# A change to a kernel

A Trainium2 kernel in raw Bass. Each change is traced through the code before it is run; then its result is given, and at the end why.

## The inputs

From the reference program:

~~~python
D_MODEL = 1024
BATCH = 1
SEQ = 1024
DEPTH = 2
N_META = 16
A_HEADS = 8
HEAD_DIM = 64
A_WIDTH = A_HEADS * HEAD_DIM
KV_RANK = 256
IDX_HEADS = 4
IDX_DIM = 64
TOPK_MAX = 256
Q_BLOCK = 128
ROPE_THETA = 500000.0
ROT_DIM = HEAD_DIM // 4
B_HEADS = 8
B_HEAD_DIM = 64
B_WIDTH = B_HEADS * B_HEAD_DIM
DECAY_LORA = 64
AAA_LORA = 64
MV_LORA = 32
GATE_LORA = 160
GN_EPS = 64e-5
FFN_HIDDEN = 4 * D_MODEL
NORM_EPS = 1e-6
A_COLS = A_WIDTH + KV_RANK + IDX_HEADS * IDX_DIM + IDX_DIM + IDX_HEADS
B_COLS = 3 * B_WIDTH + DECAY_LORA + AAA_LORA + GATE_LORA
IN_COLS = A_COLS + B_COLS
kernel_name = "hymba_dsa_rwkv7_hybrid_trunk"
~~~

The reference program's inputs, by name, type and shape:

~~~text
x: float32 [1, 1024, 1024]
meta_tokens: float32 [16, 1024]
norm_mix_pre: float32 [2, 1024]
norm_mix_post: float32 [2, 1024]
norm_ffn_pre: float32 [2, 1024]
norm_ffn_post: float32 [2, 1024]
w_in: float32 [2, 1024, 2916]
mu_shift: float32 [2, 1824]
kv_norm: float32 [2, 256]
w_uk: float32 [2, 256, 64]
w_uv: float32 [2, 256, 64]
idx_k_norm_g: float32 [2, 64]
idx_k_norm_b: float32 [2, 64]
time_w0: float32 [2, 512]
time_w2: float32 [2, 64, 512]
time_a0: float32 [2, 512]
time_a2: float32 [2, 64, 512]
time_g2: float32 [2, 160, 512]
time_k_k: float32 [2, 512]
time_k_a: float32 [2, 512]
time_r_k: float32 [2, 512]
ln_x_w: float32 [2, 512]
ln_x_b: float32 [2, 512]
w_in_vmix: float32 [1, 1024, 32]
mu_vmix: float32 [1, 32]
time_v0: float32 [1, 512]
time_v2: float32 [1, 32, 512]
w_o: float32 [2, 1024, 1024]
w_up: float32 [2, 1024, 4096]
w_down: float32 [2, 4096, 1024]
~~~

## The kernel

This version passes the check below. Parts that the changes do not touch are left out, as marked.

~~~python
from contextlib import ExitStack, contextmanager
import numpy as np
import concourse.bass as bass
from concourse import mybir
F32 = mybir.dt.float32
I32 = mybir.dt.int32
U8 = mybir.dt.uint8
ALU = mybir.AluOpType
ACT = mybir.ActivationFunctionType
P = 128
D = 1024
KT = D // P
SEQ, META = 1024, 16
T = SEQ + META
DEPTH = 2
SLICES, SW = 3, 348
W = SLICES * SW
CH = 64
NCH = -(-T // CH)
ZW = NCH * CH
HEAD = 64
# ... lines 22 to 25 left out
QB = 128
# ... lines 27 to 33 left out
DECAY = float(np.exp(-0.5))
LEVELS = 6
Z_MISC, Z_KI, Z_QI, Z_C, Z_Q, Z_R, Z_K, Z_V, Z_LORA, Z_XG = 0, 1, 2, 4, 6, 10, 14, 18, 22, 23
# ... lines 37 to 45 left out
CONSTS = dict(ident=P, ones=P, blockmean=P, rot=P, causal=P, strict=P, inv0=P, inv0t=P,
              levels=(LEVELS - 1) * P, incl=CH, nincl=CH, reset=ZW, bits=31, eps=2)
# ... lines 48 to 57 left out
U0, Z0 = 0, KT * W
SC0 = Z0 + NZ * ZW
# ... lines 60 to 64 left out
X_S0 = U0
X_Y0 = Z0 + Z_Q * ZW
X_A0 = Z0 + Z_QI * ZW
X_KK0 = SC0
MIX0 = Z0 + Z_R * ZW
# ... lines 70 to 73 left out
SM0 = VAL0 + NQB * HEAD
PT0 = SM0 + 3 * W
OSB0 = PT0 + 2 * NQB * P
ATT0 = OSB0 + 4 * P
assert ATT0 + 4 * P <= Z0
def chunk_buffers():
# ... lines 80 to 87 stand in the diff
        at[name] = space[0]
        space[0] += n
    return at
CB = chunk_buffers()
def constants():
    c = np.zeros((P, NC_), np.float32)
    def put(name, a):
        c[:, CCOL[name]:CCOL[name] + a.shape[1]] = a
    i = np.arange(P)
    row, col = np.meshgrid(i, i, indexing="ij")
    same = (row // CH) == (col // CH)
    s, t = row % CH, col % CH
    put("ident", (row == col))
    put("ones", np.ones((P, P)))
    put("blockmean", same / HEAD)
    rot = np.zeros((P, P), np.float32)
    for h in (0, HEAD):
# ... lines 105 to 109 left out
    put("strict", same & (s < t))
    put("inv0", -1.0 * (same & (t % 2 == 0) & (s == t + 1)))
    put("inv0t", -1.0 * (same & (s % 2 == 0) & (t == s + 1)))
# ... lines 113 to 115 left out
    incl = ((i % CH)[:, None] <= j[None])
# ... lines 117 to 128 left out
class Tally:
    def __init__(self, eng, sems, **credit):
        self.eng, self.sems, self.n, self.i, self.per = eng, sems, dict(credit), None, {}
    def value(self, name, more=0):
        n = self.n[name] + more
        return self.i * self.per.get(name, 0) + n if self.i is not None and self.per.get(name, 0) else n
    def next(self, name, more=1):
        self.n[name] = self.n.get(name, 0) + more
        return self.value(name)
    def skip(self, name, more):
        self.n[name] = self.n.get(name, 0) + more
    @contextmanager
    def loop(self, times, **per):
        start = dict(self.n)
        with self.eng.Fori(0, times) as i:
            self.i, self.per = i, per
            for name in per:
                self.n.setdefault(name, 0)
            yield i
            self.i, self.per = None, {}
        for name, n in self.n.items():
            was = start.get(name, 0)
            assert n - was == per.get(name, 0), (name, n - was, per.get(name, 0))
            self.n[name] = was + times * (n - was)
def trunk(nc, h_in, units, small, params, consts, rope, out):
    with ExitStack() as ctx:
# ... lines 155 to 165 left out
        ps = ctx.enter_context(nc.psum_tensor("ps", [P, 8, 512], F32))
# ... lines 167 to 169 left out
        names = (
            "dve_done", "act_done",
# ... lines 172 to 174 left out
            "tile_out", "z_ready",
            "sq_ready", "sq_used", "root_ready", "u_ready", "h_ready", "mix_ready", "hid_ready", "down_out",
            "rot_in", "rot_ready", "var_ready", "wi_ready", "wi_out", "c_ready",
            "idx_in", "logit_ready", "relu_ready", "relu_used",
# ... lines 179 to 185 stand in the diff
        landed = [ctx.enter_context(nc.semaphore(f"unit_landed{k}")) for k in range(RING)]
        block = ctx.enter_context(nc.Block())
        def tile(base, k=0, n=W, stride=W):
            return arena[:, base + k * stride:base + k * stride + n]
        def four(base, n, stride=ZW):
            return arena[:, base:base + 4 * stride].rearrange("p (g n) -> p g n", n=stride)[:, :, 0:n]
        def z(j, n=W):
            return tile(Z0, j, n, ZW)
# ... lines 194 to 197 left out
        def const(name):
            return cst[:, CCOL[name]:CCOL[name] + CONSTS[name]]
# ... lines 200 to 204 left out
        def cb(name, n):
            at = CB[name]
            return arena[:, at:at + n] if at < ARENA else ax("cos", at - ARENA, n)
        def cb4(name, n=P):
            return cb(name, 4 * n).rearrange("p (g n) -> p g n", g=4)
        def bank4(b, n=P, c0=0):
            return ps[:, b, c0:c0 + 4 * n].rearrange("p (g n) -> p g n", g=4)
        def over4(ap):
            return ap.unsqueeze(1).broadcast_to([P, 4, ap.shape[1]])
        ident = const("ident")
# ... lines 215 to 246 left out
        def _(sp):
            for k in range(RING):
                sp.dma_start(ring[:, k * D:(k + 1) * D], units[k]).then_inc(landed[k], 16)
            with sp.Fori(1, DEPTH * UNITS // RING) as i:
                for k in range(RING):
                    sp.wait_ge(S["unit_done"], i * RING + (k + 1 - RING))
                    sp.dma_start(ring[:, k * D:(k + 1) * D],
                                 units[bass.ds(i * RING + k, 1)].rearrange("a p n -> (a p) n")).then_inc(landed[k], 16)
        @block.gpsimd
        def _(pool):
# ... lines 257 to 303 left out
        def _(pe):
            w = Tally(pe, S)
            mm = nc.tensor.matmul
            def project(count, rhs, first, group=1):
                tiles_in = max(2, RING // group)
                visits = tiles_in * group // RING
                with w.loop(count // tiles_in, tile_out=tiles_in) as i:
                    for j in range(tiles_in):
                        pe.wait_ge(S["tile_out"], w.next("tile_out"))
                        b = SLICES * (j % 2)
                        for g in range(group):
                            u = j * group + g
                            pe.wait_ge(landed[u % RING], i * (16 * visits) + 16 * ((first + u) // RING + 1))
                            for k in range(KT):
                                for s in range(SLICES):
                                    ins = mm(ps[:, b + s, 0:SW],
# ... lines 320 to 322 left out
                            ins.then_inc(S["unit_done"], 1)
            def norm_sums(count, sq):
                for k in range(count):
                    pe.wait_ge(S["sq_ready"], w.next("sq_ready"))
                    for s in range(SLICES):
                        ins = mm(ps[:, s, 0:SW], const("ones"), sq[k % 2][:, slice_(s)],
                                 start=(k == 0), stop=(k == count - 1))
                    ins.then_inc(S["sq_used"], 1)
            def one(lhs, src, b, wait, done):
                pe.wait_ge(S[wait], w.next(wait))
                for s in range(SLICES):
                    ins = mm(ps[:, b + s, 0:SW], lhs, src[:, slice_(s)], start=True, stop=True)
                ins.then_inc(S[done], 1)
# ... lines 336 to 341 stand in the diff
                norm_sums(KT, sq_at)
                pe.wait_ge(S["u_ready"], w.next("u_ready"))
                project(NZA, lambda k: tile(U0, k), base)
                pe.wait_ge(S["small_in"], 32 * (l + 1))
                pe.wait_ge(S["tile_out"], w.value("tile_out", 2))
                norm_sums(2, zsq)
                one(const("blockmean"), z(Z_KI), 0, "rot_in", "rot_ready")
                one(const("blockmean"), z(20), SLICES, "rot_in", "var_ready")
                rotate([z(Z_KI), z(Z_QI), z(Z_QI + 1)])
                for b in range(NQB):
                    n = rows(b)
                    ins = nc.tensor.transpose(ps[0:n, 6, 4 * b:4 * b + 4], z(Z_MISC)[64:68, b * QB:b * QB + n],
                                              ident[64:68, 64:68])
                ins.then_inc(S["wi_ready"], 1)
                pe.wait_ge(S["idx_in"], w.next("idx_in"))
                for j, (b, k0, kn, h) in enumerate(logits):
                    pe.wait_ge(S["relu_ready"], w.next("relu_ready"))
                    r, n = HEAD * (h % 2), rows(b)
                    mm(ps[0:n, j % 4, 0:kn], z(Z_QI + h // 2)[r:r + HEAD, b * QB:b * QB + n],
                       z(Z_KI)[r:r + HEAD, k0:k0 + kn], start=True, stop=True).then_inc(S["logit_ready"], 1)
                pe.wait_ge(S["relu_ready"], w.value("relu_ready", 4))
                project(NZ - NZA, lambda k: tile(U0, k), base + NZA)
                pe.wait_ge(S["tile_out"], w.value("tile_out", 2))
# ... lines 365 to 368 left out
                for b in range(NQB):
                    n = rows(b)
                    for k in range(2):
                        ins = mm(ps[0:n, 3 + b // 8, (b % 8) * HEAD:(b % 8 + 1) * HEAD],
                                 z(Z_C + k)[:, b * QB:b * QB + n], ax("uv", k * HEAD, HEAD),
                                 start=(k == 0), stop=(k == 1))
                ins.then_inc(S["kv_ready"], 1)
                rotate([key] + [z(Z_Q + j) for j in range(4)])
                pe.wait_ge(S["attn_in"], w.next("attn_in"))
                for u in range(len(jobs) + 2):
                    if u < len(jobs):
# ... lines 380 to 382 left out
                        for k0 in range(0, SEL_W[b], 512):
                            kn = min(512, SEL_W[b] - k0)
                            c = (u % 2) * SLICES * 512 + k0
                            ins = mm(flat[0:n, c:c + kn], z(Z_Q + h // 2)[r:r + HEAD, b * QB:b * QB + n],
                                     key[r:r + HEAD, k0:k0 + kn], start=True, stop=True)
                        ins.then_inc(S["score_ready"], 1)
                    if 1 <= u <= len(jobs):
# ... lines 390 to 392 left out
                        for k0, kc in turns(b):
                            pe.wait_ge(S["pt_out"], w.next("pt_out"))
                            for kb in range(k0, k0 + kc):
                                kn = rows(kb)
                                ins = nc.tensor.transpose(ps[0:kn, 6, (kb - k0) * P:(kb - k0) * P + n],
                                                          sm[(u - 1) % 3][0:n, kb * P:kb * P + kn], ident[0:n, 0:n])
                            ins.then_inc(S["pt_ready"], 1)
                    if u >= 2:
# ... lines 401 to 406 left out
                        for kb in range(b + 1):
                            kn = rows(kb)
                            ins = mm(ps[0:n, 7, h * HEAD:(h + 1) * HEAD], pt[u % 2][0:kn, kb, 0:n], val[0:kn, kb, :],
                                     start=(kb == 0), stop=(kb == b))
                        if h == 7:
                            ins.then_inc(S["pv_ready"], 1)
                            pe.wait_ge(S["osb_ready"], w.next("osb_ready"))
                            for g in range(4):
                                ins = nc.tensor.transpose(ps[:, 7, g * P:g * P + n], osb[0:n, g * P:(g + 1) * P],
                                                          ident[0:n, 0:n])
                            ins.then_inc(S["att_turned"], 1)
# ... lines 418 to 420 left out
                def lora(a, x):
# ... lines 422 to 424 left out
                    for s in range(SLICES):
                        ins = mm(ps[:, b + s, 0:SW], a, x[:, slice_(s)], start=True, stop=True)
                    ins.then_inc(S["lora_ready"], 1)
                    njob += 1
                for g in range(4):
                    c = slice(g * P, (g + 1) * P)
# ... lines 431 to 433 left out
                    for g in range(4):
                        lora(ax("g2b")[32:64, g * P:(g + 1) * P], z(Z_MISC)[32:64])
                pe.wait_ge(S["lora_out"], w.value("lora_out", 2))
                for g in range(4):
# ... lines 438 to 496 stand in the diff
                    one(const("blockmean"), tile(X_S0, 0), SLICES, "post_in", "var_ready")
                    one(const("blockmean"), tile(X_S0, 2), 0, "post_in", "post_ready")
                    for s in range(SLICES):
                        mm(ps[:, 3 + s, 0:SW], ax("g2a")[:, c], z(Z_XG)[:, slice_(s)], start=True, stop=False)
                        ins = mm(ps[:, 3 + s, 0:SW], ax("g2b")[0:32, c], z(Z_MISC)[0:32, slice_(s)],
                                 start=False, stop=True)
                    ins.then_inc(S["post_ready"], 1)
                pe.wait_ge(S["mix_ready"], w.next("mix_ready"))
                pe.wait_ge(S["att_in"], 16 * (l + 1))
                project(KT, lambda k: tile(X_A0, k, W, ZW) if k < 4 else yv(k - 4), base + NZ)
# ... lines 507 to 513 left out
        @block.scalar
        def _(act):
            w = Tally(act, S)
            go = nc.scalar.activation
            nc.scalar.sem_inc(S["tile_out"], 2)
            nc.scalar.sem_inc(S["relu_ready"], 4)
            nc.scalar.sem_inc(S["pt_out"], 1)
            nc.scalar.sem_inc(S["lora_out"], 2)
            for name, n in (("tile_out", 2), ("relu_ready", 4), ("pt_out", 1), ("lora_out", 2)):
                w.skip(name, n)
            def squares(count, src, sq, n):
                for k in range(count):
                    act.wait_ge(S["sq_used"], w.next("sq_used"))
                    go(sq[k % 2], src(k), ACT.Square).then_inc(S["sq_ready"], 1)
                act.wait_ge(S["sq_used"], w.value("sq_used", 2))
                go(thirds(rstd), banks(0), ACT.Sqrt, bias=eps_norm, scale=1.0 / n).then_inc(S["root_ready"], 1)
            def copies(count, dst, func=ACT.Copy, group=1):
                with w.loop(count // 2, unit_done=2 * group, tile_out=2) as i:
                    for j in range(2):
                        act.wait_ge(S["unit_done"], w.next("unit_done", group))
                        go(thirds(dst(i * 2 + j)), banks(SLICES * j), func).then_inc(S["tile_out"], 1)
                        w.skip("tile_out", 1)
            def z_copies(count):
                with w.loop(count // 2, unit_done=2, tile_out=2, z_ready=2):
                    for j in range(2):
                        act.wait_ge(S["unit_done"], w.next("unit_done"))
# ... lines 540 to 545 stand in the diff
                    act.wait_ge(S["h_loaded"], w.next("h_loaded", 16 * KT))
                else:
                    act.wait_ge(S["h_ready"], w.next("h_ready"))
                squares(KT, h_at, sq_at, D)
                z_copies(NZA)
                act.wait_ge(S["z_ready"], w.value("z_ready", 1))
                squares(2, lambda k: z(Z_C + k), zsq, KV)
                act.wait_ge(S["var_ready"], w.next("var_ready"))
                go(thirds(z(21)), banks(SLICES), ACT.Sqrt, bias=eps_norm, scale=1.0).then_inc(S["root_ready"], 1)
                for j, (b, k0, kn, h) in enumerate(logits):
                    act.wait_ge(S["logit_ready"], w.next("logit_ready"))
                    act.wait_ge(S["relu_used"], w.next("relu_used"))
                    go(relu[j % 4][0:rows(b), 0:kn], ps[0:rows(b), j % 4, 0:kn], ACT.Relu).then_inc(S["relu_ready"], 1)
                z_copies(NZ - NZA)
                act.wait_ge(S["kv_ready"], w.next("kv_ready"))
                go(thirds(key), banks(0), ACT.Copy).then_inc(S["act_done"], 1)
                go(val[:, 0:8, :], ps[:, 3, :].rearrange("p (b d) -> p b d", d=HEAD), ACT.Copy)\
                    .then_inc(S["act_done"], 1)
                go(val[0:rows(8), 8, :], ps[0:rows(8), 4, 0:HEAD], ACT.Copy).then_inc(S["kv_out"], 1)
                w.skip("act_done", 2)
                for u in range(len(jobs) + 1):
# ... lines 567 to 573 left out
                    if u:
                        b, h = jobs[u - 1]
                        n = rows(b)
                        for k0, kc in turns(b):
                            act.wait_ge(S["pt_ready"], w.next("pt_ready"))
                            kn = rows(k0 + kc - 1)
                            go(pt[(u - 1) % 2][0:kn, k0:k0 + kc, 0:n],
                               ps[0:kn, 6, 0:kc * P].rearrange("p (k q) -> p k q", q=P)[:, :, 0:n],
                               ACT.Copy).then_inc(S["pt_out"], 1)
                            w.skip("pt_out", 1)
                act.wait_ge(S["attn_done"], w.next("attn_done"))
                go(z(Z_LORA)[0:64], z(Z_LORA)[0:64], ACT.Tanh).then_inc(S["act_done"], 1)
                act.wait_ge(S["act_done"], w.next("act_done"))
                go(z(Z_XG), z(Z_XG), ACT.Sigmoid).then_inc(S["act_done"], 1)
                act.wait_ge(S["act_done"], w.next("act_done"))
                go(z(Z_MISC)[0:32], z(Z_MISC)[0:32], ACT.Sigmoid).then_inc(S["act_done"], 1)
                act.wait_ge(S["act_done"], w.next("act_done"))
                act.sem_inc(S["lora_in"], 1)
                outs = [(dst, name, g) for g in range(4) for dst, name in ((X_S0, "w0"), (X_A0, "a0"))]
                outs += [(X_Y0, "v0", g) for g in range(4)] if l else []
                for j, (dst, name, g) in enumerate(outs):
                    act.wait_ge(S["lora_ready"], w.next("lora_ready"))
                    go(thirds(tile(dst, g, W, ZW)), banks(SLICES * (j % 2)), ACT.Sigmoid,
                       bias=par(l, name, g), scale=1.0).then_inc(S["lora_out"], 1)
# ... lines 598 to 625 stand in the diff
                        .then_inc(S["root_ready"], 1)
                copies(KT, lambda k: arena[:, bass.ds(k * W + MIX0, W)])
                act.wait_ge(S["tile_out"], w.value("tile_out"))
                squares(KT, mix_at, sq_at, D)
# ... lines 630 to 632 left out
                copies(MT_FFN, lambda k: arena[:, bass.ds(k * W + HID0, W)], ACT.Relu)
                copies(KT, lambda k: arena[:, bass.ds(k * W + U0, W)], group=FFN // D)
                act.wait_ge(S["tile_out"], w.value("tile_out"))
                act.sem_inc(S["down_out"], 1)
                squares(KT, f_at, sq_at, D)
        @block.vector
# ... lines 639 to 647 stand in the diff
            def scale_all(l, count, src, dst, gain, root=None):
                dve.wait_ge(S["root_ready"], w.next("root_ready"))
                do(v.reciprocal(rstd, rstd))
                for k in range(count):
                    do(v.scalar_tensor_tensor(dst(k), src(k), par(l, gain, k), rstd, ALU.mult, ALU.mult))
            def z_tile(l, j):
                dve.wait_ge(S["tile_out"], w.next("tile_out"))
                dst = arena[:, bass.ds(j * ZW + Z0, W)]
                do(v.tensor_tensor(dst, stage[:, 0:W], stage[:, 1:1 + W], ALU.subtract))
                v.scalar_tensor_tensor(dst, dst, prm[:, bass.ds(j + (l * NP_ + PCOL["mu"]), 1)],
                                              stage[:, 1:1 + W], ALU.mult, ALU.add).then_inc(S["z_ready"], 1)
                dve.wait_ge(S["z_ready"], w.next("z_ready"))
            def ropes(tiles_, tmp):
                dve.sem_inc(S["rot_in"], 1)
                for j, x in enumerate(tiles_):
                    if j + 1 < len(tiles_):
                        dve.sem_inc(S["rot_in"], 1)
# ... lines 665 to 667 left out
                    do(v.tensor_tensor(x, x, tmp, ALU.add))
# ... lines 669 to 690 left out
            def last_step():
# ... lines 692 to 694 left out
                do(v.tensor_scalar(lo, lo, 1.0, None, ALU.add))
                do(v.tensor_scalar(cand_i, lo, 16, None, ALU.logical_shift_right))
                do(v.tensor_tensor(hi, hi, cand_i, ALU.add))
# ... lines 698 to 703 left out
            def make_mask(b):
# ... lines 705 to 707 left out
                do(v.tensor_scalar(eq, x, t, None, ALU.is_equal))
                do(v.tensor_scalar(x, x, t, None, ALU.is_gt, ALU.add, accum_out=count[0:n, j:j + 1]))
                do(v.tensor_scalar(trial[0:n, j:j + 1], count[0:n, j:j + 1], -1.0, float(TOPK), ALU.mult, ALU.add))
                do(v.tensor_tensor_scan(pre, eq, eq, 0.0, ALU.add, ALU.max))
# ... lines 712 to 717 stand in the diff
                dve.sem_inc(S["u_ready"], 1)
                if l:
                    dve.wait_ge(S["h_stored"], 16 * KT * 2)
                do(v.memset(stage[:, 0:1], 0.0))
                do(v.memset(arena[:, Z0:Z0 + NZ * ZW].rearrange("p (k n) -> p k n", n=ZW)[:, :, W:ZW], 0.0))
                with w.loop(NZA, tile_out=1, dve_done=1, z_ready=1) as i:
# ... lines 724 to 727 left out
                dve.sem_inc(S["rot_in"], 1)
                dve.wait_ge(S["rot_ready"], w.next("rot_ready"))
                do(v.tensor_tensor(thirds(ki), thirds(ki), banks(0), ALU.subtract))
                do(v.tensor_tensor(z(20), ki, ki, ALU.mult))
                dve.sem_inc(S["rot_in"], 1)
# ... lines 733 to 735 left out
                do(v.tensor_scalar(ki, ki, par(l, "ib"), None, ALU.add))
# ... lines 737 to 740 left out
                dve.sem_inc(S["idx_in"], 1)
                for j, (b, k0, kn, h) in enumerate(logits):
                    n = rows(b)
                    dve.wait_ge(S["relu_ready"], w.next("relu_ready"))
                    o, r, c = sc(b)[0:n, k0:k0 + kn], relu[j % 4][0:n, 0:kn], wi[0:n, 4 * b + h:4 * b + h + 1]
                    if h == 0:
                        ins = v.tensor_scalar(o, r, c, None, ALU.mult)
                    else:
                        ins = v.scalar_tensor_tensor(o, r, c, o, ALU.mult, ALU.add)
                    ins.then_inc(S["relu_used"], 1)
# ... lines 751 to 765 left out
                dve.sem_inc(S["z_all"], 1)
# ... lines 767 to 772 left out
                dve.sem_inc(S["attn_in"], 1)
                for u in range(len(jobs) + 2):
                    if u < len(jobs):
# ... lines 776 to 782 left out
                        v.tensor_tensor_reduce(sm[u % 3][0:n, 0:k], flat[0:n, c:c + k], mask, -HEAD ** -0.5,
                                                      3.0e38, ALU.add, ALU.min, stat[0:n, 16 + u % 3:17 + u % 3]).then_inc(S["dve_done"], 1)
                        dve.wait_ge(S["dve_done"], w.next("dve_done"))
                        nc.vector.sem_inc(S["sm_ready"], 1)
                        nc.vector.sem_inc(S["scores_free"], 1)
                    if u >= 2 and jobs[u - 2][1] == 7:
# ... lines 789 to 793 left out
                        v.tensor_tensor(osb[0:n].rearrange("p (h d) -> p h d", h=8),
                                               ps[0:n, 7, :].rearrange("p (h d) -> p h d", h=8),
                                               sums.unsqueeze(2).broadcast_to([n, 8, HEAD]), ALU.mult).then_inc(S["osb_ready"], 1)
# ... lines 797 to 800 left out
                        v.tensor_copy(att_t[:, :, 0:n], bank4(7)[:, :, 0:n]).then_inc(S["att_out"], 1)
                        dve.wait_ge(S["att_out"], w.next("att_out"))
                dve.sem_inc(S["attn_done"], 1)
# ... lines 804 to 813 left out
                do(v.memset(four(X_S0, ZW)[:, :, W:ZW], 0.0))
                do(v.memset(four(X_A0, ZW)[:, :, W:ZW], 0.0))
                for g in range(4):
                    kk = tile(X_KK0, g, ZW, ZW)
                    do(v.tensor_scalar(kk, z(Z_K + g, ZW), par(l, "kk", g), None, ALU.mult))
                    do(v.tensor_tensor(yv(g), kk[:, 0:W], kk[:, 0:W], ALU.mult))
                    dve.sem_inc(S["kk_in"], 1)
                do(v.tensor_scalar(omka[:, :], par(l, "ka", 0, 4), -1.0, 1.0, ALU.mult, ALU.add))
                for g in range(4):
                    s = tile(X_S0, g, ZW, ZW)
                    do(v.tensor_tensor_scan(s, const("reset"), s, 0.0, ALU.mult, ALU.add))
                for g in range(4):
                    dve.wait_ge(S["kk_ready"], w.next("kk_ready"))
                    v.tensor_scalar(thirds(yv(g)), banks(SLICES * (g % 2)), float(HEAD), 1e-24, ALU.mult, ALU.max).then_inc(S["dve_done"], 1)
                    dve.wait_ge(S["dve_done"], w.next("dve_done"))
                    dve.sem_inc(S["kk_out"], 1)
                dve.sem_inc(S["kk_sq"], 1)
                dve.wait_ge(S["root_ready"], w.next("root_ready"))
                kk4, y4, a4, k4 = four(X_KK0, W), four(X_Y0, W), four(X_A0, W), four(Z0 + Z_K * ZW, W)
                do(v.reciprocal(y4, y4))
                do(v.tensor_tensor(kk4, kk4, y4, ALU.mult))
                for g in range(4):
                    do(v.tensor_scalar(yv(g), tile(X_A0, g, W, ZW), par(l, "ka", g), omka[:, g:g + 1],
# ... lines 837 to 887 stand in the diff
                dve.sem_inc(S["post_in"], 1)
                for g in range(4):
                    y, t0, t1, t2 = yv(g), tile(X_S0, 0), tile(X_S0, 1), tile(X_S0, 2)
                    dve.wait_ge(S["post_ready"], w.next("post_ready"))
                    do(v.tensor_tensor(thirds(y), thirds(y), banks(0), ALU.subtract))
                    do(v.tensor_tensor(t0, y, y, ALU.mult))
                    dve.sem_inc(S["post_in"], 1)
                    do(v.scalar_tensor_tensor(t2, z(Z_R + g), par(l, "rk", g), z(Z_K + g), ALU.mult, ALU.mult))
                    dve.wait_ge(S["root_ready"], w.next("root_ready"))
                    dve.sem_inc(S["post_in"], 1)
# ... lines 898 to 900 left out
                    do(v.scalar_tensor_tensor(thirds(t1), banks(0), float(HEAD), thirds(z(Z_V + g)), ALU.mult, ALU.mult))
                    do(v.scalar_tensor_tensor(y, y, par(l, "lnb", g), t1, ALU.add, ALU.add))
                    dve.wait_ge(S["post_ready"], w.next("post_ready"))
                    if g < 3:
                        dve.sem_inc(S["post_in"], 1)
                    do(v.tensor_tensor(thirds(y), thirds(y), banks(SLICES), ALU.mult))
                dve.wait_ge(S["att_in"], 16 * (l + 1))
                do(v.memset(four(X_A0, ZW)[:, :, T:W], 0.0))
                dve.sem_inc(S["mix_ready"], 1)
                w.skip("tile_out", KT)
# ... lines 911 to 914 left out
                dve.sem_inc(S["h_ready"], 1)
                scale_all(l, KT, h_at, lambda k: tile(U0, k), "ffn_pre")
                dve.sem_inc(S["u_ready"], 1)
                with w.loop(MT_FFN, tile_out=1, dve_done=1) as i:
                    dve.wait_ge(S["tile_out"], w.next("tile_out"))
                    x = arena[:, bass.ds(i * W + HID0, W)]
                    do(v.tensor_tensor(x, x, x, ALU.mult))
                dve.sem_inc(S["hid_ready"], 1)
                w.skip("tile_out", KT)
# ... lines 924 to 927 left out
                dve.sem_inc(S["h_ready"], 1)
def kernel(**inputs):
# ... lines 930 to 939 left out
    def columns(l):
# ... lines 941 to 943 left out
        vm = f["w_in_vmix"][l - 1] if l else zeros(D, 32)
# ... lines 945 to 980 left out
~~~

## The check

Each version is built for the chip and then run in the instruction-level simulator with its race detector on. The run must end, and the outputs must be finite and agree with the reference within bounds. A version can fail by a data race, a semaphore race, a deadlock, NaN or inf, wrong values, a read of memory that it has not written, or a refusal by the build. The simulator fills memory that was never written with NaN and refuses most reads of bytes that still belong to an earlier tile. The race detector takes semaphore waits and drains, with what follows from them, as order. Queue order serves between TensorE's matmuls and transposes, except in the row-tile case below; on another engine it does not order a compute instruction's write after an earlier compute instruction's read, whatever the distance. It also counts as data races, when nothing orders them, two engines on one PSUM bank and 32-partition quadrant, reads included; two matmuls from different row tiles of one tiling mode into one bank and quadrant; and two Pool instructions in which different Q7 cores both read or both write the same 16 partitions, the cores being counted from each operand's start partition. A wait on an engine's compute instruction covers its earlier compute instructions. Most reads of SBUF or PSUM bytes last written under another tensor's name are refused, padding included.

## Change 1, to the kernel above

~~~diff
--- before.py
+++ after.py
@@ -80,8 +80,9 @@
     spaces = [[X_S0 + 4 * ZW, Z0], [Z0 + Z_KI * ZW, Z0 + (Z_KI + 1) * ZW],
               [Z0 + Z_LORA * ZW, Z0 + (Z_LORA + 1) * ZW], [X_KK0 + 4 * ZW, ARENA],
               [ARENA, ARENA + 2 * W]]
-    sizes = dict(kap=512, bh=512, kh=512, vh=512, km=512, bm=512, vm=512, abt=512, akt=512, m=512, mt=512,
-                 x=512, off=512, u=512, s=512, ep=4 * (CH + 1), en=256, rt=256, lb=256, lk=256)
+    sizes = dict(kap0=512, kap1=512, bh=512, kh=512, vh=512, km=512, bm=512, vm=512, abt=512, akt=512, m=512, mt=512,
+                 x=512, off=512, u=512, s=512, ep0=4 * (CH + 1), ep1=4 * (CH + 1), en=256,
+                 rt0=256, rt1=256, lb=256, lk=256)
     at = {}
     for name, n in sizes.items():
         space = next(s for s in spaces if s[0] + n <= s[1])
@@ -179,7 +180,7 @@
             "kv_ready", "kv_out", "attn_in", "score_ready", "scores_free", "sm_ready", "prob_ready",
             "pt_ready", "pt_out", "pv_ready", "osb_ready", "att_turned", "att_out", "attn_done", "z_all",
             "lora_in", "lora_ready", "lora_out", "kk_in", "kk_ready", "kk_out", "kk_sq",
-            "rwkv_in", "exp_ready", "bd_ready", "pairs_ready", "km_out", "m_ready", "x_ready", "x_out",
+            "rwkv_in", "scan_ready", "exp_ready", "bd_ready", "pairs_ready", "km_out", "m_ready", "mt_ready", "x_ready", "x_out",
             "mx_ready", "w_ready", "w_out", "u_mm", "u_out", "s_ready", "s_out", "y_out", "rwkv_done",
             "post_in", "post_ready", "vmix_ready")
         S = {n: ctx.enter_context(nc.semaphore(n)) for n in names}
@@ -336,6 +337,69 @@
             def rotate(srcs):
                 for j, src in enumerate(srcs):
                     one(const("rot"), src, SLICES * (j % 2), "rot_in", "rot_ready")
+            def pe_chunk(w, odd):
+                bh, kh, vh, m, mt, x, off, km, bm, vm, akt, s_, u_ = (
+                    cb4(n) for n in ("bh", "kh", "vh", "m", "mt", "x", "off", "km", "bm", "vm", "akt", "s", "u"))
+                kap, rt, lb, lk = cb4("kap%d" % odd), cb4("rt%d" % odd, CH), cb4("lb", CH), cb4("lk", CH)
+                pairs = lambda half: (2 * half, 2 * half + 1)
+                half_bank = lambda b0, b1, g: ps[:, b1 if g > 1 else b0, (g % 2) * P:(g % 2 + 1) * P]
+                pe.wait_ge(S["bd_ready"], w.next("bd_ready"))
+                for g in range(4):
+                    c = slice(g * P, (g + 1) * P)
+                    mm(ps[:, 0, c], bh[:, g], kap[:, g], start=True, stop=True)
+                    mm(ps[:, 1, c], kap[:, g], bh[:, g], start=True, stop=True)
+                    mm(ps[:, 6, c], kh[:, g], kap[:, g], start=True, stop=True)
+                    mm(ps[:, 3, g * CH:(g + 1) * CH], bh[:, g], rt[:, g], start=True, stop=True)
+                    mm(ps[:, 3, 256 + g * CH:256 + (g + 1) * CH], kh[:, g], rt[:, g], start=True, stop=True)
+                    nc.tensor.transpose(ps[:, 2, c], vh[:, g], ident)
+                    nc.tensor.transpose(ps[:, 4, c], kh[:, g], ident)
+                    ins = nc.tensor.transpose(ps[:, 5, c], bh[:, g], ident)
+                ins.then_inc(S["pairs_ready"], 1)
+                for n in range(1, LEVELS):
+                    for half in range(2):
+                        pe.wait_ge(S["m_ready"], w.next("m_ready"))
+                        for g in pairs(half):
+                            ins = mm(half_bank(0, 1, g), off[:, g], m[:, g],
+                                     start=True, stop=True)
+                        ins.then_inc(S["x_ready"], 1)
+                    for half in range(2):
+                        pe.wait_ge(S["x_out"], w.next("x_out"))
+                        pe.wait_ge(S["mt_ready"], w.next("mt_ready"))
+                        if n < LEVELS - 1:
+                            for g in pairs(half):
+                                ins = mm(half_bank(4, 7, g), mt[:, g], x[:, g], start=True, stop=True)
+                            ins.then_inc(S["mx_ready"], 1)
+                        for g in pairs(half):
+                            ins = mm(half_bank(2, 5, g), x[:, g], mt[:, g], start=True, stop=True)
+                        ins.then_inc(S["mx_ready"], 1)
+                pe.wait_ge(S["km_out"], w.next("km_out"))
+                for half in range(2):
+                    for g in pairs(half):
+                        mm(half_bank(0, 1, g), kap[:, g], s_[:, g], start=True, stop=False)
+                        ins = mm(half_bank(0, 1, g), akt[:, g], vm[:, g], start=False, stop=True)
+                    ins.then_inc(S["w_ready"], 1)
+                for half in range(2):
+                    pe.wait_ge(S["mt_ready"], w.next("mt_ready"))
+                    pe.wait_ge(S["w_out"], w.next("w_out"))
+                    for g in pairs(half):
+                        ins = mm(half_bank(2, 5, g), mt[:, g], x[:, g], start=True, stop=True)
+                    ins.then_inc(S["u_mm"], 1)
+                for half in range(2):
+                    pe.wait_ge(S["u_out"], w.next("u_out"))
+                    for g in pairs(half):
+                        mm(half_bank(4, 7, g), km[:, g], vm[:, g], start=True, stop=False)
+                        mm(half_bank(4, 7, g), bm[:, g], u_[:, g], start=False, stop=True)
+                        y = ps[:, 3, g * CH:(g + 1) * CH]
+                        mm(y, s_[:, g], rt[:, g], start=True, stop=False)
+                        mm(y, vm[:, g], lk[:, g], start=False, stop=False)
+                        ins = mm(y, u_[:, g], lb[:, g], start=False, stop=True)
+                    ins.then_inc(S["s_ready"], 1)
+            def pe_chunks(w):
+                with w.loop(NCH // 2, bd_ready=2, m_ready=4 * (LEVELS - 1), x_out=4 * (LEVELS - 1),
+                            mt_ready=4 * LEVELS, km_out=2, w_out=4, u_out=4):
+                    pe_chunk(w, 0)
+                    pe_chunk(w, 1)
+                pe_chunk(w, 0)
             pe.wait_ge(S["consts_in"], 32)
             for l in range(DEPTH):
                 base = l * UNITS
@@ -438,59 +502,7 @@
                     pe.wait_ge(S["kk_out"], w.next("kk_out"))
                     one(const("blockmean"), yv(g), SLICES * (g % 2), "kk_in", "kk_ready")
                 pe.wait_ge(S["rwkv_in"], w.next("rwkv_in"))
-                kap, bh, kh, vh = (cb4(n) for n in ("kap", "bh", "kh", "vh"))
-                m, mt, x, off, km, bm, vm, akt, s_, u_ = (
-                    cb4(n) for n in ("m", "mt", "x", "off", "km", "bm", "vm", "akt", "s", "u"))
-                rt, lb, lk = cb4("rt", CH), cb4("lb", CH), cb4("lk", CH)
-                with w.loop(NCH, bd_ready=1, m_ready=LEVELS, x_out=2 * (LEVELS - 1), km_out=1, w_out=1, u_out=1):
-                    pe.wait_ge(S["bd_ready"], w.next("bd_ready"))
-                    for g in range(4):
-                        c = slice(g * P, (g + 1) * P)
-                        mm(ps[:, 0, c], bh[:, g], kap[:, g], start=True, stop=True)
-                        mm(ps[:, 1, c], kap[:, g], bh[:, g], start=True, stop=True)
-                        mm(ps[:, 2, c], kh[:, g], kap[:, g], start=True, stop=True)
-                        mm(ps[:, 3, g * CH:(g + 1) * CH], bh[:, g], rt[:, g], start=True, stop=True)
-                        mm(ps[:, 3, 256 + g * CH:256 + (g + 1) * CH], kh[:, g], rt[:, g], start=True, stop=True)
-                        nc.tensor.transpose(ps[:, 4, c], kh[:, g], ident)
-                        nc.tensor.transpose(ps[:, 5, c], bh[:, g], ident)
-                        ins = nc.tensor.transpose(ps[:, 6, c], vh[:, g], ident)
-                    ins.then_inc(S["pairs_ready"], 1)
-                    for n in range(1, LEVELS):
-                        pe.wait_ge(S["m_ready"], w.next("m_ready"))
-                        for half in range(2):
-                            for g in (2 * half, 2 * half + 1):
-                                ins = mm(ps[:, half, (g % 2) * P:(g % 2 + 1) * P], off[:, g], m[:, g],
-                                         start=True, stop=True)
-                            ins.then_inc(S["x_ready"], 1)
-                        for half in range(2):
-                            pe.wait_ge(S["x_out"], w.next("x_out"))
-                            for g in (2 * half, 2 * half + 1):
-                                c = slice(g * P, (g + 1) * P)
-                                if n < LEVELS - 1:
-                                    mm(ps[:, 7, c], mt[:, g], x[:, g], start=True, stop=True)
-                                ins = mm(ps[:, 2, c], x[:, g], mt[:, g], start=True, stop=True)
-                        ins.then_inc(S["mx_ready"], 1)
-                    pe.wait_ge(S["m_ready"], w.next("m_ready"))
-                    pe.wait_ge(S["km_out"], w.next("km_out"))
-                    for g in range(4):
-                        c = slice(g * P, (g + 1) * P)
-                        mm(ps[:, 0, c], kap[:, g], s_[:, g], start=True, stop=False)
-                        ins = mm(ps[:, 0, c], akt[:, g], vm[:, g], start=False, stop=True)
-                    ins.then_inc(S["w_ready"], 1)
-                    pe.wait_ge(S["w_out"], w.next("w_out"))
-                    for g in range(4):
-                        ins = mm(ps[:, 1, g * P:(g + 1) * P], mt[:, g], x[:, g], start=True, stop=True)
-                    ins.then_inc(S["u_mm"], 1)
-                    pe.wait_ge(S["u_out"], w.next("u_out"))
-                    for g in range(4):
-                        c = slice(g * P, (g + 1) * P)
-                        mm(ps[:, 7, c], km[:, g], vm[:, g], start=True, stop=False)
-                        mm(ps[:, 7, c], bm[:, g], u_[:, g], start=False, stop=True)
-                        y = ps[:, 3, g * CH:(g + 1) * CH]
-                        mm(y, s_[:, g], rt[:, g], start=True, stop=False)
-                        mm(y, vm[:, g], lk[:, g], start=False, stop=False)
-                        ins = mm(y, u_[:, g], lb[:, g], start=False, stop=True)
-                    ins.then_inc(S["s_ready"], 1)
+                pe_chunks(w)
                 for g in range(4):
                     c = slice(g * P, (g + 1) * P)
                     one(const("blockmean"), yv(g), 0, "post_in", "post_ready")
@@ -540,6 +552,30 @@
                         act.wait_ge(S["z_ready"], w.next("z_ready"))
                         go(thirds(stage[:, 1:1 + W]), banks(SLICES * j), ACT.Copy).then_inc(S["tile_out"], 1)
                         w.skip("tile_out", 1)
+            def act_factors(w, i, odd):
+                cs = four(X_S0, ZW)[:, :, bass.ds(i * CH, CH)]
+                go(cb4("ep%d" % odd, CH + 1)[:, :, 1:], cs, ACT.Exp, scale=-DECAY)
+                go(cb4("en", CH), cs, ACT.Exp, scale=DECAY).then_inc(S["exp_ready"], 1)
+            def act_chunk(w, i, odd, last=False):
+                act.wait_ge(S["pairs_ready"], w.next("pairs_ready"))
+                go(cb4("vm"), bank4(2), ACT.Copy)
+                go(cb4("km"), bank4(4), ACT.Copy)
+                go(cb4("bm"), bank4(5), ACT.Copy, scale=-1.0).then_inc(S["km_out"], 1)
+                act.wait_ge(S["s_out"], w.next("s_out", 2))
+                if not last:
+                    act_factors(w, i + 1, 1 - odd)
+                for n in range(1, LEVELS):
+                    for half in range(2):
+                        act.wait_ge(S["x_ready"], w.next("x_ready"))
+                        go(cb("x", 512)[:, 256 * half:256 * (half + 1)], ps[:, half, 0:256],
+                           ACT.Copy).then_inc(S["x_out"], 1)
+                for ready, dst, b, done in (("w_ready", "x", (0, 1), "w_out"), ("u_mm", "u", (2, 5), "u_out")):
+                    for half in range(2):
+                        act.wait_ge(S[ready], w.next(ready))
+                        go(cb(dst, 512)[:, 256 * half:256 * (half + 1)], ps[:, b[half], 0:256],
+                           ACT.Copy).then_inc(S[done], 1)
+                act.wait_ge(S["s_ready"], w.next("s_ready", 2))
+                go(four(X_Y0, ZW)[:, :, bass.ds(i * CH, CH)], bank4(3, CH), ACT.Copy).then_inc(S["y_out"], 1)
             act.wait_ge(S["consts_in"], 32)
             for l in range(DEPTH):
                 if l == 0:
@@ -598,28 +634,13 @@
                     w.skip("lora_out", 1)
                 act.wait_ge(S["kk_sq"], w.next("kk_sq"))
                 go(four(X_Y0, W), four(X_Y0, W), ACT.Sqrt).then_inc(S["root_ready"], 1)
-                with w.loop(NCH, s_out=1, pairs_ready=1, x_ready=2 * (LEVELS - 1), w_ready=1, u_mm=1,
-                            s_ready=1, act_done=3) as i:
-                    act.wait_ge(S["s_out"], w.next("s_out"))
-                    cs = four(X_S0, ZW)[:, :, bass.ds(i * CH, CH)]
-                    go(cb4("ep", CH + 1)[:, :, 1:], cs, ACT.Exp, scale=-DECAY).then_inc(S["act_done"], 1)
-                    go(cb4("en", CH), cs, ACT.Exp, scale=DECAY).then_inc(S["exp_ready"], 1)
-                    act.wait_ge(S["pairs_ready"], w.next("pairs_ready"))
-                    go(cb4("km"), bank4(4), ACT.Copy).then_inc(S["act_done"], 1)
-                    go(cb4("bm"), bank4(5), ACT.Copy, scale=-1.0).then_inc(S["act_done"], 1)
-                    go(cb4("vm"), bank4(6), ACT.Copy).then_inc(S["km_out"], 1)
-                    w.skip("act_done", 3)
-                    for _ in range(1, LEVELS):
-                        for half in range(2):
-                            act.wait_ge(S["x_ready"], w.next("x_ready"))
-                            go(cb("x", 512)[:, 256 * half:256 * (half + 1)], ps[:, half, 0:256],
-                               ACT.Copy).then_inc(S["x_out"], 1)
-                    act.wait_ge(S["w_ready"], w.next("w_ready"))
-                    go(cb4("x"), bank4(0), ACT.Copy).then_inc(S["w_out"], 1)
-                    act.wait_ge(S["u_mm"], w.next("u_mm"))
-                    go(cb4("u"), bank4(1), ACT.Copy).then_inc(S["u_out"], 1)
-                    act.wait_ge(S["s_ready"], w.next("s_ready"))
-                    go(four(X_Y0, ZW)[:, :, bass.ds(i * CH, CH)], bank4(3, CH), ACT.Copy).then_inc(S["y_out"], 1)
+                act.wait_ge(S["scan_ready"], w.next("scan_ready"))
+                act_factors(w, 0, 0)
+                with w.loop(NCH // 2, s_out=4, pairs_ready=2, x_ready=4 * (LEVELS - 1), w_ready=4, u_mm=4,
+                            s_ready=4) as i:
+                    act_chunk(w, i * 2, 0)
+                    act_chunk(w, i * 2 + 1, 1)
+                act_chunk(w, NCH - 1, 0, last=True)
                 for g in range(4):
                     act.wait_ge(S["var_ready"], w.next("var_ready"))
                     go(thirds(tile(X_S0, 1)), banks(SLICES), ACT.Sqrt, bias=eps_gn, scale=1.0)\
@@ -639,9 +660,9 @@
         def _(dve):
             v = nc.vector
             for name, n in (("z_ready", 1), ("sq_used", 2), ("relu_used", 4), ("scores_free", 2), ("kk_out", 2),
-                            ("s_out", 1)):
+                            ("s_out", 2)):
                 nc.vector.sem_inc(S[name], n)
-            w = Tally(dve, S, tile_out=2, relu_ready=4, z_ready=1, s_out=1)
+            w = Tally(dve, S, tile_out=2, relu_ready=4, z_ready=1, s_out=2)
             def do(ins):
                 ins.then_inc(S["dve_done"], 1)
                 dve.wait_ge(S["dve_done"], w.next("dve_done"))
@@ -712,6 +733,65 @@
                 do(v.scalar_tensor_tensor(eq, pre, trial[0:n, j:j + 1], eq, ALU.is_le, ALU.mult))
                 do(v.tensor_tensor(x, x, eq, ALU.add))
                 do(v.tensor_scalar(x, x, -NEG, NEG, ALU.mult, ALU.add))
+            def dve_operands(w, i, odd):
+                at = bass.ds(i * CH, CH)
+                ep, en = cb4("ep%d" % odd, CH + 1), cb4("en", CH)
+                dve.wait_ge(S["exp_ready"], w.next("exp_ready"))
+                for name, src, f in (("kap%d" % odd, X_KK0, ep[:, :, 0:CH]), ("bh", X_A0, en),
+                                     ("kh", Z0 + Z_K * ZW, en)):
+                    for r in (0, HEAD):
+                        v.tensor_tensor(cb4(name)[r:r + HEAD, :, r:r + CH], four(src, ZW)[r:r + HEAD, :, at],
+                                        f[r:r + HEAD], ALU.mult)
+                for r in (0, HEAD):
+                    v.tensor_copy(cb4("vh")[r:r + HEAD, :, r:r + CH], four(Z0 + Z_V * ZW, ZW)[r:r + HEAD, :, at])
+                v.tensor_tensor(cb4("rt%d" % odd, CH), four(Z0 + Z_R * ZW, ZW)[:, :, at], ep[:, :, 1:],
+                                ALU.mult).then_inc(S["bd_ready"], 1)
+            def over2(ap):
+                return ap.unsqueeze(1).broadcast_to([P, 2, ap.shape[1]])
+            def dve_chunk(w, i, odd, last=False):
+                half2 = lambda name, half: cb4(name)[:, 2 * half:2 * half + 2]
+                bank2 = lambda b0, b1, half: bank4(b1 if half else b0)[:, 0:2]
+                level = [over2(const("levels")[:, j * P:(j + 1) * P]) for j in range(LEVELS - 1)]
+                dve.wait_ge(S["pairs_ready"], w.next("pairs_ready"))
+                for half in range(2):
+                    m, mt, off, abt = (half2(n, half) for n in ("m", "mt", "off", "abt"))
+                    if half == 0:
+                        v.tensor_tensor(cb4("abt"), bank4(0), over4(const("strict")), ALU.mult)\
+                            .then_inc(S["dve_done"], 1)
+                        abt_done = w.next("dve_done")
+                    v.tensor_tensor(m, bank4(1)[:, 2 * half:2 * half + 2], over2(const("inv0")), ALU.mult)\
+                        .then_inc(S["dve_done"], 1)
+                    m_done = w.next("dve_done")
+                    dve.wait_ge(S["dve_done"], abt_done)
+                    v.tensor_tensor(off, abt, level[0], ALU.mult)
+                    dve.wait_ge(S["dve_done"], m_done)
+                    v.tensor_tensor(m, m, over2(ident), ALU.add).then_inc(S["m_ready"], 1)
+                    do(v.tensor_tensor(mt, abt, over2(const("inv0t")), ALU.mult))
+                    v.tensor_tensor(mt, mt, over2(ident), ALU.add).then_inc(S["mt_ready"], 1)
+                for n in range(1, LEVELS):
+                    for half in range(2):
+                        m, mt, off, abt = (half2(k, half) for k in ("m", "mt", "off", "abt"))
+                        if n < LEVELS - 1:
+                            dve.wait_ge(S["mx_ready"], w.next("mx_ready"))
+                            v.tensor_tensor(off, abt, level[n], ALU.mult)
+                            v.tensor_tensor(m, m, bank2(4, 7, half), ALU.subtract).then_inc(S["m_ready"], 1)
+                        dve.wait_ge(S["mx_ready"], w.next("mx_ready"))
+                        v.tensor_tensor(mt, mt, bank2(2, 5, half), ALU.subtract).then_inc(S["mt_ready"], 1)
+                        if n == 1:
+                            if half == 0:
+                                v.tensor_tensor(cb4("akt"), bank4(6), over4(const("strict")), ALU.mult)
+                            else:
+                                v.tensor_tensor(cb4("lb", CH), bank4(3, CH), over4(const("nincl")), ALU.mult)
+                                v.tensor_tensor(cb4("lk", CH), bank4(3, CH, 256), over4(const("incl")), ALU.mult)
+                if not last:
+                    dve_operands(w, i + 1, 1 - odd)
+                for half in range(2):
+                    s_ = half2("s", half)
+                    dve.wait_ge(S["s_ready"], w.next("s_ready"))
+                    do(v.tensor_tensor(s_, s_, bank2(4, 7, half), ALU.add))
+                    grown = cb4("ep%d" % odd, CH + 1)[:, 2 * half:2 * half + 2, CH:CH + 1].broadcast_to([P, 2, P])
+                    v.tensor_tensor(s_, s_, grown, ALU.mult).then_inc(S["s_out"], 1)
+                    dve.wait_ge(S["s_out"], w.next("s_out"))
             dve.wait_ge(S["consts_in"], 32)
             for l in range(DEPTH):
                 scale_all(l, KT, h_at, lambda k: tile(U0, k), "mix_pre")
@@ -837,51 +917,18 @@
                                        ALU.mult, ALU.add))
                 do(v.tensor_tensor(k4, k4, y4, ALU.mult))
                 do(v.tensor_tensor(a4, a4, kk4, ALU.mult))
-                for name in ("kap", "bh", "kh", "vh", "s"):
+                for name in ("kap0", "kap1", "bh", "kh", "vh", "s"):
                     do(v.memset(cb4(name), 0.0))
-                do(v.memset(cb4("ep", CH + 1)[:, :, 0:1], 1.0))
+                do(v.memset(cb4("ep0", CH + 1)[:, :, 0:1], 1.0))
+                do(v.memset(cb4("ep1", CH + 1)[:, :, 0:1], 1.0))
+                dve.sem_inc(S["scan_ready"], 1)
                 dve.sem_inc(S["rwkv_in"], 1)
-                strict, incl, nincl = over4(const("strict")), over4(const("incl")), over4(const("nincl"))
-                eye = over4(ident)
-                level = [over4(const("levels")[:, j * P:(j + 1) * P]) for j in range(LEVELS - 1)]
-                m, mt, off, abt, akt, s_ = (cb4(n) for n in ("m", "mt", "off", "abt", "akt", "s"))
-                with w.loop(NCH, exp_ready=1, bd_ready=1, pairs_ready=1, mx_ready=LEVELS - 1, s_ready=1,
-                            s_out=1, m_ready=LEVELS, dve_done=8 + 8 + 2 * (LEVELS - 2) + 1) as i:
-                    at = bass.ds(i * CH, CH)
-                    ep, en = cb4("ep", CH + 1), cb4("en", CH)
-                    dve.wait_ge(S["exp_ready"], w.next("exp_ready"))
-                    for name, src, f in (("kap", X_KK0, ep[:, :, 0:CH]), ("bh", X_A0, en), ("kh", Z0 + Z_K * ZW, en)):
-                        for r in (0, HEAD):
-                            do(v.tensor_tensor(cb4(name)[r:r + HEAD, :, r:r + CH], four(src, ZW)[r:r + HEAD, :, at],
-                                               f[r:r + HEAD], ALU.mult))
-                    for r in (0, HEAD):
-                        do(v.tensor_copy(cb4("vh")[r:r + HEAD, :, r:r + CH],
-                                         four(Z0 + Z_V * ZW, ZW)[r:r + HEAD, :, at]))
-                    v.tensor_tensor(cb4("rt", CH), four(Z0 + Z_R * ZW, ZW)[:, :, at], ep[:, :, 1:],
-                                           ALU.mult).then_inc(S["bd_ready"], 1)
-                    dve.wait_ge(S["bd_ready"], w.next("bd_ready"))
-                    dve.wait_ge(S["pairs_ready"], w.next("pairs_ready"))
-                    do(v.tensor_tensor(abt, bank4(0), strict, ALU.mult))
-                    do(v.tensor_tensor(m, bank4(1), over4(const("inv0")), ALU.mult))
-                    do(v.tensor_tensor(m, m, eye, ALU.add))
-                    do(v.tensor_tensor(mt, abt, over4(const("inv0t")), ALU.mult))
-                    do(v.tensor_tensor(mt, mt, eye, ALU.add))
-                    do(v.tensor_tensor(akt, bank4(2), strict, ALU.mult))
-                    do(v.tensor_tensor(cb4("lb", CH), bank4(3, CH), nincl, ALU.mult))
-                    do(v.tensor_tensor(cb4("lk", CH), bank4(3, CH, 256), incl, ALU.mult))
-                    v.tensor_tensor(off, abt, level[0], ALU.mult).then_inc(S["m_ready"], 1)
-                    dve.wait_ge(S["m_ready"], w.next("m_ready"))
-                    for n in range(1, LEVELS):
-                        dve.wait_ge(S["mx_ready"], w.next("mx_ready"))
-                        if n < LEVELS - 1:
-                            do(v.tensor_tensor(m, m, bank4(7), ALU.subtract))
-                            do(v.tensor_tensor(off, abt, level[n], ALU.mult))
-                        v.tensor_tensor(mt, mt, bank4(2), ALU.subtract).then_inc(S["m_ready"], 1)
-                        dve.wait_ge(S["m_ready"], w.next("m_ready"))
-                    dve.wait_ge(S["s_ready"], w.next("s_ready"))
-                    do(v.tensor_tensor(s_, s_, bank4(7), ALU.add))
-                    v.tensor_tensor(s_, s_, ep[:, :, CH:CH + 1].broadcast_to([P, 4, P]), ALU.mult).then_inc(S["s_out"], 1)
-                    dve.wait_ge(S["s_out"], w.next("s_out"))
+                dve_operands(w, 0, 0)
+                with w.loop(NCH // 2, exp_ready=2, pairs_ready=2, mx_ready=2 * (4 * LEVELS - 6), s_ready=4,
+                            s_out=4, dve_done=2 * 7) as i:
+                    dve_chunk(w, i * 2, 0)
+                    dve_chunk(w, i * 2 + 1, 1)
+                dve_chunk(w, NCH - 1, 0, last=True)
                 w.skip("y_out", NCH)
                 dve.wait_ge(S["y_out"], w.value("y_out"))
                 dve.sem_inc(S["rwkv_done"], 1)
~~~

### Trace

1. The hunks in order.
 - `chunk_buffers`: `kap`, `ep` and `rt` become pairs (`kap0/1`, `ep0/1`, `rt0/1`), 512+260+256 more columns.
 - Names: semaphores `scan_ready` and `mt_ready` are added.
 - TensorE: `pe_chunk` splits the levels, w, u and s into halves over banks (0,1), (4,7) and (2,5). Pairs go to banks 0, 1, 6, 3, 2, 4, 5. `pe_chunks` runs 8 trips of two chunks plus one.
 - TensorE call site: the old loop is replaced by `pe_chunks(w)`.
 - ScalarE: `act_factors` (ep, en, `exp_ready`) and `act_chunk` are added, the factors of chunk i+1 being made inside chunk i.
 - ScalarE call site: a `scan_ready` wait, then the loop.
 - VectorE: the `s_out` credit becomes 2. `dve_operands` and `dve_chunk` are added, the operands of chunk i+1 being built before the `s_ready` waits of chunk i.
 - VectorE call site: memsets for both parities, `scan_ready`, operands 0, then the loop.

2. Space. ZW = 17·64 = 1088 and W = 1044, so Z0 = 8352. With z tiles 0 to 23, SC0 = 34464. The 32 hidden tiles must lie in `arena` apart from the 8 tiles at U0, so ARENA is at least 8352 + 33408 = 41760. Space 0 has 4000: seven 512s, then ep0, giving 3844. Spaces 1 and 2 hold vm, abt and akt, m. Space 3 has at least 41760−34464−4352 = 2944: mt, x, off, u, s (2560), then ep1 gives 2820. Space 4 has 2088, against at most 5·256 = 1280 for en, rt0, rt1, lb, lk. Everything fits.

3. Do the tallies match their loops? NCH = 17, so 8 trips of two plus one.
 - `mx_ready` increments per chunk: 4 levels × 4 + 2 = 18, and two chunks give 36 = 2·(24−6).
 - `m_ready`: 2 + 8 = 10 incremented, 10 awaited.
 - `mt_ready`: 2 + 10 = 12 incremented; TensorE awaits 10 + 2.
 - `dve_done`: abt, m, mt, then m, mt, then two s additions = 7, so 14 per trip.
 - ScalarE: x 10, w 2, u 2, s 2 per chunk, which match.
 - `s_out`: credit 2, ScalarE awaits 2, 4, ..., 34, and the next layer starts at 36 = 2 + 34.
 No assertion fires and no count is short.

4. Can the early factors overwrite live data? `act_factors(w, i + 1, 1 - odd)` follows `act.wait_ge(S["s_out"], w.next("s_out", 2))`, so both halves of chunk i−1 have used `ep(1-odd)` in `grown`. The readers of `en` for chunk i end before `bd_ready` i, and ScalarE has waited for `pairs_ready` i behind it. The first factors wait for `scan_ready`, which follows the awaited scans and memsets. This closes.

5. First level. VectorE reads bank 0 for abt, then bank 1 for m half 0, and raises `m_ready` 1. TensorE then writes bank 0 (g = 0, 1) while VectorE reads bank 1 for half 1. Bank 1 is written only after `m_ready` 2. `off` half 0 waits for `abt_done`, and the m addition waits for `m_done`. TensorE writes banks 4, 2, 7, 5 only after an `x_out`, and ScalarE issued the vm, km and bm copies before it, so the wait covers them. No conflict.

6. Middle level, n = 2. `m_ready` 3 covers off and the bank 4 read of half 0. `mt_ready` 3 covers the bank 2 read. Half 1 uses `m_ready` 4 and `mt_ready` 4 for banks 7 and 5. Banks 0 and 1 were released by both `x_out` waits. The reads of bank 6 (akt) and bank 3 (lb, lk) carry no increment, but later `m_ready` increments come after them in VectorE's order, and TensorE awaits those before w. An in-place subtraction on m or mt finds its earlier write completed, because `mx_ready` came from TensorE after the matching `m_ready` or `mt_ready` wait. Closes.

7. Tail within a chunk. w writes banks 0 and 1 after the last x copies. u writes banks 2 and 5 after `mt_ready` 11 and 12. s writes 4, then 7, and y writes bank 3 in both halves, while ScalarE waits for both `s_ready` increments before reading bank 3. VectorE changes s half 0 while TensorE works with s half 1. Sound.

8. Operands of chunk i+1 overwrite bh, kh and vh during chunk i. TensorE read those only in the pairs phase, and VectorE awaited `pairs_ready` i. kap and rt alternate. This also holds.

9. Does anything hold TensorE back at the chunk boundary? Its first line is `pe.wait_ge(S["bd_ready"], w.next("bd_ready"))`. For chunk 1 that increment comes from `dve_operands(w, i + 1, 1 - odd)`, placed before VectorE's first `s_ready` wait of chunk 0. Its own input is `exp_ready` 2, raised by ScalarE before its level copies of chunk 0. So `bd_ready` 2 depends on nothing that follows the s and y matmuls of chunk 0.

10. After the second `s_ready` increment of chunk 0, TensorE may go straight to the pairs of chunk 1. It writes `mm(ps[:, 3, g * CH:(g + 1) * CH], bh[:, g], rt[:, g], ...)`. ScalarE, released by the same `s_ready`, runs `go(four(X_Y0, ZW)..., bank4(3, CH), ACT.Copy).then_inc(S["y_out"], 1)`. Within these chunks TensorE has no wait for `y_out`; the printed wait is VectorE's, after the whole loop. In the removed code the factors followed the y copy on ScalarE and also waited for `s_out`, and `bd_ready` needed them. That chain is gone.

11. A second pair at the same boundary: `nc.tensor.transpose(ps[:, 4, c], kh[:, g], ident)` writes bank 4 while VectorE runs `do(v.tensor_tensor(s_, s_, bank2(4, 7, half), ALU.add))` on bank 4. TensorE does not await `s_out`. The Trainium skill's PSUM page says that TensorE writing a bank and quadrant while ScalarE or VectorE reads it is a collision, not arbitrated by the hardware. Both pairs touch the same bytes too.

12. Does the state matmul add a third? `kap` times `s_` of chunk 1 comes after the `m_ready` waits of chunk 1, which VectorE raises after finishing s. That is ordered, so only the pairs phase is exposed.

13. Weighing. Counts, space and buffer lifetimes hold, and no cycle of waits appears. The unordered bank 3 and bank 4 accesses recur at every chunk boundary, from the first one, whatever the timing. A race report is therefore expected before any value comparison; bank 3 against the y copy or bank 4 against the state addition should be named.

Verdict before the run: it fails with a data race (chance of passing: 4 in 100).

### Result

The version failed with a data race.

~~~text
PsumBankConflict: PSUM bank conflict (core 0): PE WRITE(ps) and the earlier DVE READ(ps) both use PSUM bank 4, partitions 0-31, and nothing orders them: the earlier instruction is DVE instruction #894 and engine PE is only synchronized with DVE instructions through #893.
Prior Instruction I-9746 : DVE TensorTensor wait:S[s_ready]>=R[DVE_tmp_9743] out=[dt.float32@arena_set+40864:[[41760, 128], [1, 256]]] in=[dt.float32@arena_set+40864:[[41760, 128], [1, 256]], dt.float32@ps_set+2048:[[4096, 128], [1, 256]]] op=AluOpType.add  update:S[dve_done]++1
Current Instruction I-2168 :  PE Matmult out=[dt.float32@ps_set+2048:[[4096, 128], [1, 128]]] in=[dt.float32@cst_set:[[2913, 128], [1, 128]], dt.float32@arena_set+5888:[[41760, 128], [1, 128]]] start_tensor_calc=True stop_tensor_calc=True is_transpose=True tile_size=(128, 128) tile_position=(0, 0) 
~~~

## Trying a fix

Steps 10 and 11 found it. PE instruction I-2168 transposes into bank 4; DVE I-9746, #894, is the `s_` addition, and PE knows DVE only through #893. TensorE must await `s_out` for bank 4 and `y_out` for bank 3 between chunks.

~~~diff
--- before.py
+++ after.py
@@ -304,5 +304,5 @@
         @block.tensor
         def _(pe):
-            w = Tally(pe, S)
+            w = Tally(pe, S, s_out=2)
             mm = nc.tensor.matmul
             def project(count, rhs, first, group=1):
@@ -395,7 +395,9 @@
                         ins = mm(y, u_[:, g], lb[:, g], start=False, stop=True)
                     ins.then_inc(S["s_ready"], 1)
+                pe.wait_ge(S["s_out"], w.next("s_out", 2))
+                pe.wait_ge(S["y_out"], w.next("y_out"))
             def pe_chunks(w):
                 with w.loop(NCH // 2, bd_ready=2, m_ready=4 * (LEVELS - 1), x_out=4 * (LEVELS - 1),
-                            mt_ready=4 * LEVELS, km_out=2, w_out=4, u_out=4):
+                            mt_ready=4 * LEVELS, km_out=2, w_out=4, u_out=4, s_out=4, y_out=2):
                     pe_chunk(w, 0)
                     pe_chunk(w, 1)
~~~

Both waits follow the chunk's second `s_ready`, so no cycle arises: the state additions and the y copy need nothing later from TensorE. With the credit of 2, `s_out` is awaited at 4 to 36 in the first layer and `y_out` at 1 to 17; the loop shares are 4 and 2. Banks 0, 1, 2, 5 and 6 were already released. The remaining risk is a hidden fault in left-out code, such as the reuse of the `cos` columns. Chance of passing: 88 in 100.

The patched version passed the check.

The run confirms that the two waits and their counts hold in the simulator; the patched version was not run on a chip. The patch cures the fault by real ordering, with more order than needed. It gives up the overlap of the next pairs into banks 0, 1, 6, 2 and 5 with the y copy and state additions. Waits placed just before the first writes to banks 3 and 4 would keep only the three matmuls of g = 0 into banks 0, 1 and 6 ahead of them, because the loop over `g` mixes the banks. To keep the rest, the writes to banks 3 and 4 would also have to be issued after those to the other banks. The first half's `s_out` suffices for bank 4.

## Why change 1 failed

The rule comes from the check: TensorE and another engine may not touch one PSUM bank and 32-partition quadrant unordered. The replaced code made the factors only after `s_out`, and after the y copy in ScalarE's order, so `bd_ready` implied that both bank readers were finished.

A chip is exposed too: the Trainium skill's PSUM page says such a collision is not arbitrated and that colliding readers mostly get wrong data, and the transpose can overwrite sums not yet read. How often it would strike was not measured.

The trace in hindsight. The forecast before the first run was right. Step 11 decided it, on step 9's finding that `bd_ready` 2 precedes the `s_ready` waits of chunk 0. Step 10's bank 3 pair follows from the same lines; no run reported it, and the patched version orders it with `y_out`. Step 2 took the arena size from 32 hidden tiles, whose base and count stand in left-out lines; the printed row length 41760 confirms the figure, and offsets 5888 and 40864 agree with its packing. The counts of step 3 hold: 18 `mx_ready`, 10 `m_ready`, 12 `mt_ready` and 7 `dve_done` per chunk. The closures in steps 4 to 8 and 12 fit the patched version, which keeps those lines and passed.

To carry over. When operand preparation for the next loop trip moves ahead of the current trip's tail, list every PSUM bank that another engine still reads or writes in the tail. For each, find a TensorE wait before the next trip's first write to that bank that follows from the end of that access, directly or through the waits of other engines.
